# SwiGLU hidden-operand buffer `hcomb`: flattened to fourteen rows per slot, wider row pitch, reordered low halves

A Trainium2 kernel in raw Bass, reviewed for correctness before it was run.

## The reference

~~~python
import math
import jax, jax.numpy as jnp
from jax import lax
import numpy as np
D_MODEL = 1024
BATCH = 1
SEQ = 2048
DEPTH = 1
DEC_BATCH = 1
DEC_SEQ = 32
PAST_LEN = 512
CHUNK = 64
N_META = 16
D_LRU = 1024
LRU_HEADS = 8
LRU_BLOCK = D_LRU // LRU_HEADS
LRU_C = 8.0
CONV_W = 4
D_POOL = 1024
POOL_WINDOWS = (2, 4, 8, 16)
POOL_GROUPS = len(POOL_WINDOWS)
POOL_GROUP = D_POOL // POOL_GROUPS
POOL_MAX = 16
D_FF = ((8 * D_MODEL // 3 + 255) // 256) * 256
D_IN = D_LRU + D_POOL + 2 * D_MODEL
EPS = 1e-6
kernel_name = 'hawk_pool_hybrid_stream_step'
def _rmsnorm(x, g):
    x32 = x.astype(jnp.float32)
    y = x32 * lax.rsqrt(jnp.mean(x32 * x32, axis=-1, keepdims=True) + EPS)
    return (y * g.astype(jnp.float32)).astype(x.dtype)
def _causal_conv(x, prev, w, b):
    T = x.shape[1]
    xe = jnp.concatenate([prev, x], axis=1)
    y = b + w[0] * xe[:, 0:T]
    for k in range(1, CONV_W):
        y = y + w[k] * xe[:, k:k + T]
    return y, xe[:, -(CONV_W - 1):]
def _lin_combine(left, right):
    a_l, b_l = left
    a_r, b_r = right
    return a_l * a_r, a_r * b_l + b_r
def _rg_lru(x, pos, h0, w_r, b_r, w_i, b_i, lam):
    B, T, C = x.shape
    xh = x.reshape(B, T, LRU_HEADS, LRU_BLOCK)
    r = jax.nn.sigmoid(jnp.einsum('bthi,hij->bthj', xh, w_r).reshape(B, T, C) + b_r)
    i = jax.nn.sigmoid(jnp.einsum('bthi,hij->bthj', xh, w_i).reshape(B, T, C) + b_i)
    log_a = LRU_C * r.astype(jnp.float32) * jax.nn.log_sigmoid(lam.astype(jnp.float32))
    a = jnp.exp(log_a)
    mult = jnp.sqrt(-jnp.expm1(2.0 * log_a))
    mult = jnp.where((pos == 0)[None, :, None], 1.0, mult)
    bt = mult * (i * x).astype(jnp.float32)
    bt = bt.at[:, 0].add(a[:, 0] * h0.astype(jnp.float32))
    _, h = lax.associative_scan(_lin_combine, (a, bt), axis=1)
    return h.astype(x.dtype), h[:, -1].astype(x.dtype)
def _pool_mix(x, pos, prev, w_g, scale):
    B, T, C = x.shape
    P = POOL_MAX - 1
    xe_raw = jnp.concatenate([prev, x], axis=1)
    xe = xe_raw.astype(jnp.float32)
    cs = jnp.cumsum(xe, axis=1)
    cs = jnp.concatenate([jnp.zeros_like(cs[:, :1]), cs], axis=1)
    outs = []
    for g, w in enumerate(POOL_WINDOWS):
        lo, hi = g * POOL_GROUP, (g + 1) * POOL_GROUP
        s = cs[:, P + 1:P + 1 + T, lo:hi] - cs[:, P + 1 - w:P + 1 - w + T, lo:hi]
        cnt = jnp.minimum(w, pos + 1).astype(jnp.float32)[None, :, None]
        outs.append(s / cnt)
    pooled = jnp.concatenate(outs, axis=-1)
    d = (pooled - xe[:, P:]).astype(x.dtype).reshape(B, T, POOL_GROUPS, POOL_GROUP)
    y = jnp.einsum('btgi,gij->btgj', d, w_g).reshape(B, T, C) * scale
    return y, xe_raw[:, -P:]
def _mixer(xn, pos, conv_prev, h0, pool_prev, w_in, conv_w, conv_b, w_r, b_r, w_i, b_i,
           lam, pool_w, pool_scale, w_br_a, w_br_b, w_out):
    proj = xn @ w_in
    x_a, x_b, g_a, g_b = jnp.split(proj, [D_LRU, D_LRU + D_POOL, D_LRU + D_POOL + D_MODEL], axis=-1)
    c_a, conv_state = _causal_conv(x_a, conv_prev, conv_w, conv_b)
    y_a, h_last = _rg_lru(c_a, pos, h0, w_r, b_r, w_i, b_i, lam)
    y_b, pool_state = _pool_mix(x_b, pos, pool_prev, pool_w, pool_scale)
    merged = jax.nn.sigmoid(g_a) * (y_a @ w_br_a) + jax.nn.sigmoid(g_b) * (y_b @ w_br_b)
    return merged @ w_out, conv_state, h_last, pool_state
def _swiglu(xn, w_gu, w_down):
    gu = xn @ w_gu
    g, u = jnp.split(gu, [D_FF], axis=-1)
    return (jax.nn.silu(g) * u) @ w_down
def setup_inputs(seed: int = 0) -> dict:
    key = jax.random.key(seed)
    ks = jax.random.split(key, 26)
    f32 = jnp.float32
    nrm = lambda k, s, sc: jax.random.normal(k, s, f32) * sc
    u = jax.random.uniform(ks[10], (DEPTH, D_LRU), f32, 0.9, 0.999)
    a_base = u ** (1.0 / LRU_C)
    lam = jnp.log(a_base) - jnp.log1p(-a_base)
    return {
        'x_prompt': nrm(ks[0], (BATCH, SEQ, D_MODEL), 1.0),
        'x_sample': nrm(ks[1], (DEC_BATCH, DEC_SEQ, D_MODEL), 1.0),
        'state_conv': nrm(ks[2], (DEPTH, DEC_BATCH, CONV_W - 1, D_LRU), 1.0),
        'state_lru': nrm(ks[3], (DEPTH, DEC_BATCH, D_LRU), 0.5),
        'state_pool': nrm(ks[4], (DEPTH, DEC_BATCH, POOL_MAX - 1, D_POOL), 1.0),
        'meta_tokens': nrm(ks[5], (N_META, D_MODEL), 1.0),
        'norm1_g': 1.0 + nrm(ks[6], (DEPTH, D_MODEL), 0.05),
        'w_in': nrm(ks[7], (DEPTH, D_MODEL, D_IN), D_MODEL ** -0.5),
        'conv_w': nrm(ks[8], (DEPTH, CONV_W, D_LRU), CONV_W ** -0.5),
        'conv_b': nrm(ks[9], (DEPTH, D_LRU), 0.01),
        'lam': lam,
        'w_r': nrm(ks[11], (DEPTH, LRU_HEADS, LRU_BLOCK, LRU_BLOCK), LRU_BLOCK ** -0.5),
        'b_r': nrm(ks[12], (DEPTH, D_LRU), 0.01),
        'w_i': nrm(ks[13], (DEPTH, LRU_HEADS, LRU_BLOCK, LRU_BLOCK), LRU_BLOCK ** -0.5),
        'b_i': nrm(ks[14], (DEPTH, D_LRU), 0.01),
        'pool_w': nrm(ks[15], (DEPTH, POOL_GROUPS, POOL_GROUP, POOL_GROUP), POOL_GROUP ** -0.5),
        'pool_scale': 1.0 + nrm(ks[16], (DEPTH, D_POOL), 0.05),
        'w_br_a': nrm(ks[17], (DEPTH, D_LRU, D_MODEL), D_LRU ** -0.5),
        'w_br_b': nrm(ks[18], (DEPTH, D_POOL, D_MODEL), D_POOL ** -0.5),
        'w_out': nrm(ks[19], (DEPTH, D_MODEL, D_MODEL), D_MODEL ** -0.5),
        'norm2_g': 1.0 + nrm(ks[20], (DEPTH, D_MODEL), 0.05),
        'w_gu': nrm(ks[21], (DEPTH, D_MODEL, 2 * D_FF), D_MODEL ** -0.5),
        'w_down': nrm(ks[22], (DEPTH, D_FF, D_MODEL), D_FF ** -0.5),
        'final_g': 1.0 + nrm(ks[23], (D_MODEL,), 0.05),
    }
def reference(x_prompt, x_sample, state_conv, state_lru, state_pool, meta_tokens,
              norm1_g, w_in, conv_w, conv_b, lam, w_r, b_r, w_i, b_i, pool_w, pool_scale,
              w_br_a, w_br_b, w_out, norm2_g, w_gu, w_down, final_g):
    B = x_prompt.shape[0]
    meta = jnp.broadcast_to(meta_tokens[None].astype(x_prompt.dtype), (B, N_META, D_MODEL))
    xp = jnp.concatenate([meta, x_prompt], axis=1)
    xs = x_sample
    Tp, Ts = xp.shape[1], xs.shape[1]
    pos_p = jnp.arange(Tp, dtype=jnp.int32)
    pos_s = PAST_LEN + jnp.arange(Ts, dtype=jnp.int32)
    zconv = jnp.zeros((B, CONV_W - 1, D_LRU), xp.dtype)
    zh = jnp.zeros((B, D_LRU), xp.dtype)
    zpool = jnp.zeros((B, POOL_MAX - 1, D_POOL), xp.dtype)
    cp_l, hp_l, pp_l, cs_l, hs_l, ps_l = [], [], [], [], [], []
    for l in range(DEPTH):
        lw = (w_in[l], conv_w[l], conv_b[l], w_r[l], b_r[l], w_i[l], b_i[l], lam[l],
              pool_w[l], pool_scale[l], w_br_a[l], w_br_b[l], w_out[l])
        mp, c_p, h_p, p_p = _mixer(_rmsnorm(xp, norm1_g[l]), pos_p, zconv, zh, zpool, *lw)
        ms, c_s, h_s, p_s = _mixer(_rmsnorm(xs, norm1_g[l]), pos_s, state_conv[l], state_lru[l],
                                   state_pool[l], *lw)
        xp = xp + mp
        xs = xs + ms
        xp = xp + _swiglu(_rmsnorm(xp, norm2_g[l]), w_gu[l], w_down[l])
        xs = xs + _swiglu(_rmsnorm(xs, norm2_g[l]), w_gu[l], w_down[l])
        cp_l.append(c_p); hp_l.append(h_p); pp_l.append(p_p)
        cs_l.append(c_s); hs_l.append(h_s); ps_l.append(p_s)
    y_prompt = _rmsnorm(xp, final_g)[:, N_META:]
    y_sample = _rmsnorm(xs, final_g)
    return (y_prompt, y_sample, jnp.stack(cp_l), jnp.stack(hp_l), jnp.stack(pp_l),
            jnp.stack(cs_l), jnp.stack(hs_l), jnp.stack(ps_l))
_drawn_inputs = setup_inputs
def setup_inputs(seed=0):
    import zlib
    import numpy as np
    out = dict(_drawn_inputs(seed))
    spreads = {}
    factors = {'b_r': 24.251, 'b_i': 8.0}
    for name, (base, spread) in spreads.items():
        noise = np.random.default_rng([zlib.crc32(name.encode()), seed]).standard_normal(out[name].shape)
        drawn = base * np.exp(spread * noise) if base else spread * noise
        out[name] = __import__('jax').numpy.asarray(drawn.astype(out[name].dtype))
    for name, factor in factors.items():
        out[name] = (out[name] * factor).astype(out[name].dtype)
    return out
~~~

## The kernel before

This version passed the check below.

Parts that the change does not touch are left out, as marked.

~~~python
import itertools
import numpy as np
import concourse.bass as bass
from concourse import mybir
from contextlib import ExitStack
P = 128
D = 1024
KT = D // P
SEQ, META, DEC = 2048, 16, 32
NB = 5
SB = 2
PT = (432, 416, 384, 416, 416)
BW = (432, 416, 416, 416, 416)
LO = (META, 0, 0, 0, 0)
OFF = (0, 432, 848, 1264, 1680)
COLS = 2096
OUT = 2080
W = 432
LW = 416
OW = 448
CH, PH = 3, 15
WINDOWS = (2, 4, 8, 16)
TW = PH + W
FF = 2816
FT = FF // P
PAIRS = FT // 2
EPS = 1e-6
LRU_C = 8.0
RING = 3
RAW = 3
XR = 4
NT = 3
TH = (348, 346, 346)
TO = (0, 696, 1388)
HW = 348
PROD = (1, 2, 6, 5, 7, 3, 4)
ROLE = {1: 0, 6: 0, 7: 0, 4: 0, 2: 1, 5: 2, 3: 2}
OPENS = (1, 5, 2)
ENDS = (4, 3, 2)
COMBO = {1: 0, 3: 1, 5: 2, 7: 3, 6: 4, 2: 5, 4: 6}
PLAIN = {1: 0, 2: 1, 4: 3}
SUMMED = {6: 0, 3: 1, 7: 2, 5: 3}
GROUPS = ((0, 1), (2, 3), (4, 5), (6, 7), (8, 9, 10))
LASTG = len(GROUPS) - 1
GCOL = (0, 1024, 2048, 3072, 4096)
NCH = 3 * PAIRS
CHUNKS = (0, 8, 8, 9, 8)
EARLY = (("xa", 4), ("xa", 7), ("h", 1), ("h", 2), ("h", 3))
PREPARE = {b: EARLY + ((("a", 1), ("a", 4), ("a", 7)) if b == NB - 1 else (("a", 4), ("b", 1), ("b", 4), ("b", 7))) for b in range(1, NB)}
G1, CW0, CB, BR, BI, LAM, PSC, G2, GF = 0, 1, 5, 6, 7, 8, 9, 10, 11
NCST = 12
S_CP, S_CS, S_HP, S_HS, S_PP, S_PS, NST = 0, 3, 6, 7, 8, 23, 38
LATE = ((), (), (), (0, 1), (3,), (4,), (5,), (6,))
THEN = ((), (), (), (2,), (), (), (), ())
QUAD = ((0, 1, 2), (3, 4, 5))
GA = ((1, 2, 3), (4, 5, 6, 7))
GBP = ((0,), (1, 2), (3,), (4, 5))
# ... lines 58 to 91 left out
STEPS = ffn_steps()
LAST_STEPS = ((0, 0), (0, 1), (3, 0), (3, 1), (2, 0), (2, 1), (4, 0), (4, 1), (5, 0), (5, 1), (1, 0), (6, 0), (1, 1), (6, 1))
TAIL = (4, 5, 1, 6)
HALF_SUM = ((6, 0), (6, 1))
# ... lines 96 to 130 left out
ORDER, BANKS, NEEDS = place()
JOB = {name: n for n, name in enumerate(ORDER)}
BANK = dict(zip(ORDER, BANKS))
NEED = dict(zip(ORDER, NEEDS))
MIXED = [BANKS[:JOB[("gu", 0, 0, 0, 0, 0)]].count(q) for q in range(8)]
# ... lines 136 to 143 left out
            elif s in ("xa", "ga", "gb", "a", "xb", "b", "o"):
                out.append((s, b, i))
    for s in range(NT):
        for what, i in STEPS:
            if what == "dn" and dn_units(i) == 14:
                out += [(what, s, i, 2 * k + mp) for k, mp in dn_steps(s, i)]
            else:
                out += [(what, s, i, k) for k in range(7)]
    return out
SLOTS = slot_order()
SLOT = {name: n for n, name in enumerate(SLOTS)}
NS = len(SLOTS)
PARTED = {0: 4, 1: 2}
STORED = [name for name in SLOTS if len(name) == 3 and name[1] == 1 and name[0] != "b"] + [("w", 0, j) for j in range(KT)]
RAWS = {(s, i): n for n, (s, _, i) in enumerate(STORED)}
NSIDE = 4 * NB + 4
NORM_ORDER = (0, 4, 1, 5, 2, 6, 3, 7)
FINISH = {(1, 2): (0,), (1, 3): (1,), (1, 4): (2,), (1, 5): (3,), (2, 0): (4, 5), (2, 1): (6, 7)}
CORDER = (0, 5, 1, 4, 2, 3, 6)
CFROM = {0: 11, 5: 11, 1: 11, 4: 11, 2: 3, 3: 7, 6: 11}
DIFFS = ("T1", "T3", "T2", "T4")
BESIDE_B = {1: (0,), 3: (5,), 5: (1,)}
BESIDE_O = {2: ("T1", "T3"), 3: ("T2",), 4: (4,), 5: (2,), 6: (3,)}
BESIDE_GU = {1: (0,), 4: (5,)}
BESIDE_DN = {1: (1,), 3: ("T1",), 4: ("T3",), 5: ("T2",), 6: (4,), 7: (2,), 8: (3,)}
def slot_end(n):
    name = SLOTS[n]
    if name[0] == "gu":
        return JOB[name[:3] + (0, name[3], 1)] + 1
    if name[0] == "dn":
        k, mp = (name[3], 1) if dn_units(name[2]) == 7 else divmod(name[3], 2)
        return JOB[name[:3] + (mp, k, 1)] + 1
    s, b, i = name
    return JOB[("w", 0, 2 * (i // 2 * 2) + 3) if s == "w" else (s, b, i)] + 1
def slot_width(n):
    name = SLOTS[n]
    return 768 if name[0] == "dn" and dn_units(name[2]) == 14 else KT * P
LANDED = [16 * (n // 4 + 1) for n in range(NS)]
NARROW = SLOT[("b", NB - 1, 0)]
# ... lines 183 to 194 left out
PLACE, PREV = places(16, RING, True)
RELEASE = list(itertools.accumulate(PREV, max))
RAW_PLACE, RAW_PREV = places(12, RAW, False)
RAW_RELEASE = list(itertools.accumulate(RAW_PREV, max))
# ... lines 199 to 220 left out
def build(nc, dx, dwm, dws, dcst, dfix, dst0, graw, draw, dy, dst, fused, sgu, sdn, x1s, ys):
    f32 = mybir.dt.float32
    f32r = mybir.dt.float32r
    ALU = mybir.AluOpType
    ACT = mybir.ActivationFunctionType
    MUL, ADD, SUB = ALU.mult, ALU.add, ALU.subtract
    base = -(-nc.sbuf_base // 64) * 64
    ctx = ExitStack()
    with ctx:
        def sem(name):
            return ctx.enter_context(nc.semaphore(name))
# ... lines 232 to 241 left out
        xring = at(e0 + 14304, "xring", [P, XR, LW])
        work = at(e0, "work", [P, 15, HW])
        a0 = e0 + 21216
        xhi, xlo = at(a0, "xhi", [P, KT, OW], f32r), at(a0 + 14336, "xlo", [P, KT, OW], f32r)
        yhi, ylo = at(a0 + 28672, "yhi", [P, KT, OW], f32r), at(a0 + 43008, "ylo", [P, KT, OW], f32r)
        sring, sraw = at(a0 + 57344, "sring", [P, 2, 2, 4 * P], f32r), at(a0 + 65536, "sraw", [P, 2, 4 * P])
        tbuf = at(a0 + 69632, "tbuf", [P, 3, TW])
        rstd0, rstd1 = at(a0 + 75008, "rstd_n0", [P, W]), at(a0 + 76736, "rstd_n1", [P, LW])
        lac = at(a0 + 78400, "lac", [P, 7, KT])
        ycomb = at(a0 + 1792, "ycomb", [P, 7, 2, 4, HW], f32r)
        m0 = a0 + 79744
        mhi, mlo = at(m0, "mhi", [P, KT, OW], f32r), at(m0 + 14336, "mlo", [P, KT, OW], f32r)
        ga, gb = at(m0 + 28672, "ga", [P, KT, LW]), at(m0 + 41984, "gb", [P, KT, W])
        state = at(m0 + 55808, "state", [P, KT, NST])
        sums = at(m0 + 57024, "sums", [P, 2, LW], f32r)
        main = at(m0 + 61248, "main", [P, KT, LW])
        sq, tot = at(m0 + 74560, "sq", [P, 2, W]), at(m0 + 78016, "tot", [P, W])
        fix = at(m0 + 79744, "fix", [P, 64])
        rstd2 = at(m0 + 80000, "rstd_n2", [P, LW])
        xres = at(m0, "xres", [P, KT, W])
        pbuf = at(m0, "pbuf", [P, 2, 4, 4 * P])
        wextra = at(m0 + 16384, "wextra", [P, 2, KT * P], f32r)
        xacc = at(m0, "xacc", [P, KT, 2 * HW])
        hcomb = at(m0 + 22272, "hcomb", [P, 3, 2, 7, HW], f32r)
        nsq, ntot = at(m0 + 61248, "nsq", [P, 2, 2 * HW]), at(m0 + 66816, "ntot", [P, 2 * HW])
        tailsq, tailsum = at(a0, "tailsq", [P, 8, 2, HW]), at(a0 + 22272, "tailsum", [P, 2, 2, HW])
        nrstd, nsum = at(m0 + 69600, "nrstd", [P, 2 * HW]), at(m0 + 72384, "nsum", [P, 2, 2 * HW], f32r)
        rstd = [rstd0, rstd1, rstd2]
        opnd = [(xhi, xlo), (yhi, ylo)]
        ps = ctx.enter_context(nc.psum_tensor("ps", [P, 8, 512], f32))
        consts_in, tables_in = sem("consts_in"), sem("tables_in")
        x_next, y_kept = [sem(f"x_next{k}") for k in range(XR)], sem("y_kept")
        x_left, x1_kept, x1_in = sem("x_left"), sem("x1_kept"), [sem(f"x1_in{q}") for q in range(8)]
        prep_in, prep_out, prep_step = [sem("prep_in0"), sem("prep_in1")], [sem("prep_out0"), sem("prep_out1")], sem("prep_step")
        y_made, y_in, y_diff, a_hi, a_lo = sem("y_made"), [sem("y_in0"), sem("y_in1"), sem("y_in2")], sem("y_diff"), sem("a_hi"), sem("a_lo")
        silu3, h_mult, h_diff = sem("silu3"), sem("h_mult"), sem("h_diff")
        t_sq, t_sum = sem("t_sq"), sem("t_sum")
        n_sq, n_sum, n_hi, n_lo, n_rstd = sem("n_sq"), sem("n_sum"), sem("n_hi"), sem("n_lo"), sem("n_rstd")
        x_in = [sem(f"x_in{k}") for k in range(KT)]
        raw_in, sraw_in = [sem(f"raw_in{q}") for q in range(4)], [sem("sraw_in0"), sem("sraw_in1")]
        w_hi, w_lo, s_hi, s_lo = sem("w_hi"), sem("w_lo"), sem("s_hi"), sem("s_lo")
        y_stored, y_sent, state_stored = [sem("y_stored0"), sem("y_stored1")], sem("y_sent"), sem("state_stored")
# ... lines 284 to 301 left out
        merged, m_hi, m_lo = sem("merged"), sem("m_hi"), sem("m_lo")
        h_hi, h_lo = sem("h_hi"), sem("h_lo")
        y_done = sem("y_done")
        block = ctx.enter_context(nc.Block())
        def bank(name):
            return ps[:, BANK[name], :]
        def both(name, width):
            first = BANK[name] // 2 * 2
            return ps[:, first:first + 2, 0:width]
        def clear(name):
            return cleared[BANK[name] // 2], NEED[name] + 1
# ... lines 313 to 446 left out
        def _(pool):
# ... lines 448 to 506 left out
            def load_acc(s):
                for n, (k, mp) in enumerate(((0, 0), (0, 1), (2, 0), (2, 1), (3, 0), (3, 1), (6, 0), (6, 1))):
# ... lines 509 to 514 left out
                    pool.dma_start(xacc[:, tile:tile + 2, cols], x1s[tile:tile + 2, :, TO[s] + cols.start:TO[s] + cols.stop]
                                   .rearrange("k p c -> p k c")).then_inc(x1_in[n], 16)
            def quarter(s, kh, h, first, landed):
                cols = slice(TO[s] + h * TH[s], TO[s] + h * TH[s] + TH[s])
                pool.dma_start(work[:, first:first + 4, 0:TH[s]],
# ... lines 520 to 575 left out
            for s in range(NT - 1):
                pool.wait_ge(y_kept, 16 * KT * NB)
                plain_quarters(s + 1)
                pool.wait_ge(h_lo, 4 * PAIRS * (s + 1))
                mixed_quarters(s + 1)
                last_quarter(s + 1)
# ... lines 582 to 586 left out
        def _(pe):
# ... lines 588 to 603 left out
            def hold(name):
                if NEED[name]:
                    pe.wait_ge(cleared[BANK[name] // 2], NEED[name])
                else:
                    for q in range(2):
                        pe.wait_ge(drained[BANK[name] + q], MIXED[BANK[name] + q])
            def product(out, wh, wl, c, xh, xl, first, last, chain=False):
                for q, (wt, x) in enumerate(((wh, xh), (wh, xl), (wl, xh))):
                    mm = nc.tensor.matmul(out, wt[:, c * P:(c + 1) * P], x, start=(first and q == 0), stop=(last and q == 2), skip_group_check=chain)
                return mm
            def full(name, x, before=()):
                s, b, i = name
                xh, xl = x
                wh, wl = weights(SLOT[name]) if SLOT[name] not in PARTED else (ring(SLOT[name])[:, 0, :], ring(SLOT[name])[:, 1, :])
                free(name)
                cols = slice(0, BW[b]) if s in ("xa", "xb") else live(b)
                out = bank(name)[:, 0:cols.stop - cols.start]
                for k in range(KT):
                    for sm, v in dict(before).get(k, ()):
                        pe.wait_ge(sm, v)
                    if SLOT[name] in PARTED:
                        weights_part(SLOT[name], k)
                    mm = product(out, wh, wl, k, xh[:, k, cols], xl[:, k, cols], k == 0, k == KT - 1)
                mm.then_inc(ready, 1)
            def column_sum(name):
                kind, b, _ = name
# ... lines 630 to 650 left out
            def tail_sum(h):
# ... lines 652 to 660 left out
                for q in (6, 7):
                    pe.wait_ge(t_sq, q + 1)
                    for j in range(2):
                        mm = nc.tensor.matmul(out, ones[:].bitcast(f32), tailsq[:, q, j, 0:w], start=False, stop=q == 7 and j == 1)
                mm.then_inc(ready, 1)
            def gate_up(s, p):
                for k, prod in enumerate(PROD):
                    wh, wl = weights(SLOT[("gu", s, p, k)])
                    c = COMBO[prod]
                    if p == 0:
# ... lines 671 to 673 left out
                    for v in range(2):
                        out = bank(("gu", s, p, 0, k, v))[:, 0:TH[s]]
                        for j in range(4):
                            mm = product(out, wh, wl, 4 * v + j, ycomb[:, c, 0, j, 0:TH[s]], ycomb[:, c, 1, j, 0:TH[s]],
                                         j == 0 and prod in OPENS, j == 3 and prod in ENDS, True)
                        mm.then_inc(ready, 1)
                    if (p, k) == (0, 5):
                        if s:
                            half_sums(s - 1)
                        else:
                            column_sum(("n2", NB - 1, 0))
            def down(s, g):
                n, width = s * PAIRS + GROUPS[g][-1] + 1, len(GROUPS[g])
                def part(k, mp, terms):
                    wh, wl = weights(SLOT[("dn", s, g, k if width == 2 else 2 * k + mp)])
                    c, first = COMBO[PROD[k]], 4 * mp if width == 2 else 0
                    for v in range(2):
                        out = bank(("dn", s, g, mp, k, v))[:, 0:TH[s]]
                        for t in terms:
                            z = GROUPS[g][t] % 3
                            mm = product(out, wh, wl, first + width * v + t, hcomb[:, z, 0, c, 0:TH[s]], hcomb[:, z, 1, c, 0:TH[s]],
                                         t == 0 and PROD[k] in OPENS, t == width - 1 and PROD[k] in ENDS, True)
                        if terms[-1] == width - 1:
                            mm.then_inc(ready, 1)
                steps = dn_steps(s, g)
                if width == 3:
                    pe.wait_ge(h_hi, 4 * n - 4)
                    pe.wait_ge(h_lo, 4 * n - 4)
                    for k, mp in steps[:4]:
                        hold(("dn", s, g, mp, k, 0))
                        part(k, mp, (0, 1))
                pe.wait_ge(h_hi, 4 * n)
                pe.wait_ge(h_lo, 4 * n)
                for i, (k, mp) in enumerate(steps):
                    if width == 3 and i < 4:
                        part(k, mp, (2,))
                    else:
                        hold(("dn", s, g, mp, k, 0))
                        part(k, mp, tuple(range(width)))
                    if s == NT - 1 and g == LASTG and (k, mp) in HALF_SUM:
                        tail_sum(1 - mp)
            def gates(b, p):
                wh, wl = side(side_unit(b, p))
                ch, cl = y_of(b)
                for j in range(2):
# ... lines 719 to 721 left out
                    for q, s in enumerate(("gr", "gi")):
                        free((s, b, h))
                        product(bank((s, b, h))[:, 0:BW[b]], wh, wl, 2 * j + q, ch[:, h, 0:BW[b]], cl[:, h, 0:BW[b]],
                                True, True).then_inc(ready, 1)
            def fuse(g):
                ph, pl = side(g)
                (ah, al), (bh, bl) = weights(SLOT[("w", 0, 2 * g)]), weights(SLOT[("w", 0, 2 * g + 1)])
                for q in range(4):
                    name, half = ("w", 0, 4 * g + q), slice(512 * (q % 2), 512 * (q % 2) + 512)
                    free(name)
                    product(bank(name), ph, pl, q // 2, ah[:, half], al[:, half], True, False)
                    product(bank(name), ph, pl, 2 + q // 2, bh[:, half], bl[:, half], False, True).then_inc(ready, 1)
            pe.wait_ge(setup, 1)
            for _ in range(10):
# ... lines 736 to 783 left out
        def _(act):
            A = nc.scalar.activation
# ... lines 786 to 794 left out
            def part_hi(n, q):
# ... lines 796 to 799 left out
                cols = part_cols(n, q)
                A(ring(n)[:, 0, cols], raw_of(n)[:, cols], ACT.Copy).then_inc(w_hi if q == PARTED[n] - 1 else first_hi, 1)
            def split_side(v):
                act.wait_ge(sraw_in[v % 2], 16 * (v // 2 + 1))
                if v >= 2:
                    act.wait_ge(ready, side_end(v - 2))
                A(sring[:, v % 2, 0, :], sraw[:, v % 2, :], ACT.Copy).then_inc(s_hi, 1)
            def ahead(b, s, i):
                for n in splits_after(SLOT[(s, b, i)]):
# ... lines 809 to 823 left out
            def sum_part(kind, b):
                act.wait_ge(sq_summed, sq_index(kind, b, 7) + 1)
                if sum_index(kind, b):
                    done(sum_before(kind, b))
                A(sums[:, 0, :], tot[:, 0:LW], ACT.Copy).then_inc(sum_hi, 1)
            def root(name, q):
                kind, b, _ = name
# ... lines 831 to 839 left out
            def normed(b, k):
                act.wait_ge(xr_done, (b - 1) * KT + k + 1)
                A(x_of(b)[0][:, k, 0:LW], tmp[:, 4 + k % 2, 0:LW], ACT.Copy, scale=cst[:, G1, k:k + 1]).then_inc(xn_hi, 1)
                if k < XR:
                    stream(b, k + XR)
                elif b < NB - 1:
                    stream(b + 1, k - XR)
            def conv_in(b, h):
# ... lines 848 to 857 left out
                out = bank(name)
                A(t[:, CH:CH + pt], out[:, 0:pt], ACT.Copy).then_inc(xa_t, 1)
                if b == SB:
                    A(t[:, 2 * CH + pt:2 * CH + pt + DEC], out[:, pt:pt + DEC], ACT.Copy).then_inc(xa_t, 1)
                A(gb[:, h, 0:BW[b]], out[:, 0:BW[b]], ACT.Identity, bias=cst[:, CB, h:h + 1],
                  scale=cst[:, CW0 + 3, h:h + 1]).then_inc(drained[BANK[name]], 1)
            def conv_out(b, h):
                act.wait_ge(tap, upto(b, h + 1, 3, 6))
                A(y_of(b)[0][:, h, 0:BW[b]], gb[:, h, 0:BW[b]], ACT.Copy).then_inc(c_hi, 1)
            def sigmoid(name, out, made):
                b, k = name[1:]
# ... lines 869 to 874 left out
            def heads(b, p):
# ... lines 876 to 899 left out
                for j in range(2):
                    h = 2 * p + j
                    act.wait_ge(scanned, upto(b, h + 1, 1, 2))
                    A(y_of(b)[0][:, h, 0:bw], tmp[:, 4 * j, 0:bw], ACT.Copy).then_inc(ya_hi, 1)
            def fused_ahead(g):
                ahead(0, "w", 2 * g)
                ahead(0, "w", 2 * g + 1)
                split_side(g + 2)
            def fused_out(g):
                for q in range(4 * g, 4 * g + 4):
                    done(("w", 0, q))
                    if q >= 6:
                        act.wait_ge(fused_saved[q % 6], 16 * (q // 6))
                    A(chunk(q), bank(("w", 0, q)), ACT.Copy).then_inc(drained[BANK[("w", 0, q)]], 1)
            def quad(q):
                for j in range(4):
# ... lines 916 to 949 left out
                for j in range(4):
                    h = 4 * q + j
                    act.wait_ge(scanned, h + 1)
                    A(y_of(0)[0][:, h, 0:W], part(j, 0), ACT.Copy).then_inc(ya_hi, 1)
                    if j == 0:
                        ahead(0, "ga", 6 if q else 3)
# ... lines 956 to 967 left out
            def window_in(b, k):
# ... lines 969 to 977 left out
                if b == SB:
                    A(t[:, PH:PH + pt], out[:, 0:pt], ACT.Copy).then_inc(xb_t, 1)
                    A(t[:, 2 * PH + pt:2 * PH + pt + DEC], out[:, pt:pt + DEC], ACT.Copy).then_inc(drained[BANK[name]], 1)
                else:
                    A(t[:, PH:PH + pt], out[:, 0:pt], ACT.Copy).then_inc(drained[BANK[name]], 1)
            def window_out(b, k):
                pt, d = PT[b], tmp[:, 4 * (k % 2) + 2, :]
                act.wait_ge(d_done, b * KT + k + 1)
                A(y_of(b)[0][:, k, 0:pt], d[:, PH:PH + pt], ACT.Copy).then_inc(d_hi, 1)
                if b == SB:
                    A(y_of(b)[0][:, k, pt:pt + DEC], d[:, 2 * PH + pt:2 * PH + pt + DEC], ACT.Copy).then_inc(d_hi, 1)
            def operand_hi(s, c):
                w, q = TH[s], CORDER.index(c)
# ... lines 991 to 996 left out
                else:
                    act.wait_ge(y_diff, 4 * s + {4: 3, 2: 1, 3: 2, 6: 4}[c])
                A(ycomb[:, c, 0, :, 0:w], work[:, CFROM[c]:CFROM[c] + 4, 0:w], ACT.Copy).then_inc(a_hi, 1)
            def operands(s, plan, at):
                for c in plan.get(at, ()):
                    if c not in DIFFS:
                        operand_hi(s, c)
            def tap_out(s, p, k, first):
                name = gu(s, p, k)
                done(name)
                A(work[:, first:first + 8:7, 0:TH[s]], both(name, TH[s]), ACT.Copy).then_inc(cleared[BANK[name] // 2], 1)
            def norm_square(s, i):
                n, w, m = KT * s + i, 2 * TH[s], NORM_ORDER[i]
# ... lines 1010 to 1013 left out
            def norm_part(s):
                act.wait_ge(n_sum, KT * (s + 1))
                A(nsum[:, 0, 0:2 * TH[s]], ntot[:, 0:2 * TH[s]], ACT.Copy).then_inc(n_hi, 1)
            def norm_root(s):
                w = TH[s]
# ... lines 1019 to 1021 left out
            def gate_up(s, p):
                n, w, z = s * PAIRS + p, TH[s], p % 3
                for k in range(7):
                    if k == 0:
                        if p == 0:
                            act.wait_ge(a_lo, 7 * s + 6)
                        else:
                            act.wait_ge(h_mult, n)
                            act.wait_ge(h_lo, 4 * n - 3)
                        tap_out(s, p, 0, 0)
                        if s and p == 1:
# ... lines 1033 to 1041 left out
                    elif k == 5:
                        if p == PAIRS - 1:
                            ahead_of("gu", s, p, 5)
                        act.wait_ge(*clear(gu(s, p, 5)))
                        A(work[:, 0:3, 0:w], work[:, 0:3, 0:w], ACT.Silu).then_inc(silu3, 1)
                    if p == 0 and k < 4:
                        for i in (2 * k, 2 * k + 1):
# ... lines 1049 to 1057 left out
                    if p == PAIRS - 1 and s < NT - 1:
                        operands(s + 1, BESIDE_GU, k)
                    if k < 5 or k == 5 and p < PAIRS - 1:
                        ahead_of("gu", s, p, k)
                name = gu(s, p, 6, 0)
                done(name)
                act.wait_ge(h_lo, 4 * n)
                A(work[:, 6, 0:w], bank(name)[:, 0:w], ACT.Silu).then_inc(cleared[BANK[name] // 2], 1)
                if s == 0 and p == 1:
                    act.wait_ge(state_stored, 16)
                elif s == 0 and p == 2:
                    act.wait_ge(y_kept, 16 * KT * NB)
                elif p == 2:
                    act.wait_ge(y_done, KT * s)
                rest = splits_after(SLOT[("gu", s, p, 6)])
                if p == PAIRS - 1:
                    split_hi(rest[0])
                act.wait_ge(h_mult, n + 1)
                A(hcomb[:, z, 0, 0:2, 0:w], work[:, 7:10:2, 0:w], ACT.Copy).then_inc(h_hi, 1)
                if p == PAIRS - 1:
                    split_hi(rest[1])
                act.wait_ge(h_diff, 3 * n + 2)
                A(hcomb[:, z, 0, 2:5, 0:w], work[:, 3:6, 0:w], ACT.Copy).then_inc(h_hi, 1)
                if p < PAIRS - 1:
                    ahead_of("gu", s, p, 6)
                act.wait_ge(cleared[BANK[name] // 2], NEED[name] + 2)
                A(hcomb[:, z, 0, 5, 0:w], work[:, 10, 0:w], ACT.Copy).then_inc(h_hi, 1)
                act.wait_ge(h_diff, 3 * n + 3)
                A(hcomb[:, z, 0, 6, 0:w], work[:, 6, 0:w], ACT.Copy).then_inc(h_hi, 1)
            def tail_square(k, mp):
                w = TH[-1]
                n = [step for step in LAST_STEPS if step[0] in TAIL].index((k, mp))
                tile, half = part_of(PROD[k], 2 * mp)
                act.wait_ge(*clear(dn(NT - 1, LASTG, mp, k)))
                A(tailsq[:, n, :, 0:w], xacc[:, tile:tile + 2, half * w:half * w + w], ACT.Square).then_inc(t_sq, 1)
            def tail_root(h):
                w, name = TH[-1], ("n3", NT - 1, h)
                done(name)
                A(nrstd[:, h * w:h * w + w], bank(name)[:, 0:w], ACT.Sqrt, bias=epsc[:, 0:1],
                  scale=1.0 / D).then_inc(cleared[BANK[name] // 2], 1)
            def last_down():
                s, g = NT - 1, LASTG
                for at, (k, mp) in enumerate(LAST_STEPS):
                    ahead_of("dn", s, g, 2 * k + mp)
                    if at == 2:
                        A(warm[:], epsc[:], ACT.Sqrt)
                    if (k, mp) == (1, 1):
# ... lines 1105 to 1115 left out
            for k in range(KT):
                act.wait_ge(x_in[k], 16)
                A(xhi[:, k, 0:W], xres[:, k, :], ACT.Copy, scale=cst[:, G1, k:k + 1]).then_inc(xn_hi, 1)
                if k in (1, 3, 5):
                    part_hi(0, k // 2 + 1)
# ... lines 1121 to 1131 left out
            for b in range(NB):
# ... lines 1133 to 1216 left out
                for m in range(KT):
                    act.wait_ge(merged, n8 + m + 1)
                    A(merged_of(b)[0][:, m, live(b)], ga[:, m, :], ACT.Copy).then_inc(m_hi, 1)
                    if b == NB - 1:
                        operands(0, BESIDE_B, m)
# ... lines 1222 to 1252 left out
        def _(dve):
            V = nc.vector
            def done(name):
                dve.wait_ge(ready, JOB[name] + 1)
            def square_sum(kind, b, m):
# ... lines 1258 to 1260 left out
                if m == 0:
                    V.tensor_copy(tot[:, 0:width], sq[:, n % 2, 0:width]).then_inc(sq_summed, 1)
                else:
                    dve.wait_ge(sq_summed, n)
                    V.tensor_tensor(tot[:, 0:width], tot[:, 0:width], sq[:, n % 2, 0:width], ADD).then_inc(sq_summed, 1)
            def sum_rest(kind, b):
                dve.wait_ge(sum_hi, sum_index(kind, b) + 1)
# ... lines 1268 to 1272 left out
            def invert(name, q):
                b = name[1]
                width = LW if q else W
                dve.wait_ge(*drain(name))
                V.reciprocal(rstd[q][:, 0:width], rstd[q][:, 0:width]).then_inc(rstd_done[q], 1)
                dve.wait_ge(rstd_done[q], b if q == 1 else b + 1)
            def normalize(b, k):
# ... lines 1280 to 1434 left out
            def window(b, k):
# ... lines 1436 to 1454 left out
                for q in range(g + 1):
# ... lines 1456 to 1458 left out
                    first = 2 * span - 1
                    V.tensor_tensor(out[:, first:width], src[:, first:width], src[:, first - span:width - span], ADD).then_inc(wsum, 1)
                    src, span = out, 2 * span
                dve.wait_ge(wsum, sums + g + 1)
# ... lines 1463 to 1465 left out
                d = tmp[:, 4 * j + 2, :]
                V.scalar_tensor_tensor(d[:, PH:width], src[:, PH:width], 1.0 / WINDOWS[g], t[:, PH:width], MUL, SUB).then_inc(d_done, 1)
            def window_lo(b, k):
                pt, d = PT[b], tmp[:, 4 * (k % 2) + 2, :]
# ... lines 1470 to 1521 left out
            def finish(s, i):
                w, m = 2 * TH[s], NORM_ORDER[i]
                dve.wait_ge(n_rstd, 2 * s + 2)
                V.scalar_tensor_tensor(xacc[:, m, 0:w], xacc[:, m, 0:w], cst[:, GF, m:m + 1], nrstd[:, 0:w], MUL, MUL).then_inc(y_done, 1)
            def add_out(s, p, k, first, made):
                name, c = gu(s, p, k), work[:, first:first + 8:7, 0:TH[s]]
                done(name)
                dve.wait_ge(*clear(gu(s, p, made)))
# ... lines 1530 to 1546 left out
                elif (p, k) == (1, 0):
                    if s:
                        norm_invert(s - 1, 0)
                    else:
                        invert_half(0)
                elif (p, k) == (1, 1):
                    if s:
                        norm_invert(s - 1, 1)
                    else:
                        invert_half(1)
                        dve.wait_ge(rstd_done[2], NB + 1)
                for i in FINISH.get((p, k), ()):
                    if s:
                        finish(s - 1, i)
                    else:
                        make_y(NB - 1, i)
            def gate_up(s, p):
                n, w, z = s * PAIRS + p, TH[s], p % 3
                hl = hcomb[:, z, 1, :, 0:w]
                hh = hcomb[:, z, 0, :, 0:w]
                early = p == PAIRS - 1
                rest = splits_after(SLOT[("gu", s, p, 6)])
                for k in range(7):
                    if (k or not after_gu(s, "gu", p)) and not (early and k == 6):
                        ahead_of("gu", s, p, k)
                    beside(s, p, k)
                    if k == 1:
                        add_out(s, p, 1, 0, 0)
                    elif k == 4:
                        add_out(s, p, 4, 2, 3)
                    elif k == 5:
                        add_out(s, p, 5, 1, 2)
                        if early:
                            ahead_of("gu", s, p, 6)
                        dve.wait_ge(*clear(gu(s, p, 5)))
                        dve.wait_ge(silu3, n + 1)
                        V.tensor_tensor(work[:, 7:10, 0:w], work[:, 7:10, 0:w], work[:, 0:3, 0:w], MUL).then_inc(h_mult, 1)
                        dve.wait_ge(h_mult, n + 1)
                        V.tensor_tensor(work[:, 3:5, 0:w], work[:, 8:10, 0:w], work[:, 7:9, 0:w], SUB).then_inc(h_diff, 1)
                        dve.wait_ge(h_diff, 3 * n + 1)
                        V.tensor_tensor(work[:, 5, 0:w], work[:, 9, 0:w], work[:, 3, 0:w], SUB).then_inc(h_diff, 1)
                    if p == PAIRS - 1 and s < NT - 1:
                        operands(s + 1, BESIDE_GU, k)
                if not early:
                    dve.wait_ge(h_hi, 4 * n + 1)
                    V.tensor_tensor(hl[:, 0:2, :], work[:, 7:10:2, 0:w], hh[:, 0:2, :].bitcast(f32), SUB).then_inc(h_lo, 1)
                name = gu(s, p, 6)
                done(name)
                dve.wait_ge(*clear(name))
                V.tensor_tensor(work[:, 10, 0:w], bank(name)[:, 0:w], work[:, 6, 0:w], MUL).then_inc(cleared[BANK[name] // 2], 1)
                dve.wait_ge(cleared[BANK[name] // 2], NEED[name] + 2)
                dve.wait_ge(h_diff, 3 * n + 2)
                V.tensor_tensor(work[:, 6, 0:w], work[:, 10, 0:w], work[:, 5, 0:w], SUB).then_inc(h_diff, 1)
                if early:
                    split_lo(rest[0])
                    dve.wait_ge(h_hi, 4 * n + 1)
                    V.tensor_tensor(hl[:, 0:2, :], work[:, 7:10:2, 0:w], hh[:, 0:2, :].bitcast(f32), SUB).then_inc(h_lo, 1)
                    split_lo(rest[1])
                dve.wait_ge(h_hi, 4 * n + 2)
                V.tensor_tensor(hl[:, 2:5, :], work[:, 3:6, 0:w], hh[:, 2:5, :].bitcast(f32), SUB).then_inc(h_lo, 1)
                if not early:
                    for q in rest:
                        split_lo(q)
                if early or not before_dn(s, p):
                    hidden_rest(s, p)
            def hidden_rest(s, p):
                n, w, z = s * PAIRS + p, TH[s], p % 3
                hl, hh = hcomb[:, z, 1, :, 0:w], hcomb[:, z, 0, :, 0:w]
                dve.wait_ge(h_hi, 4 * n + 3)
                V.tensor_tensor(hl[:, 5, :], work[:, 10, 0:w], hh[:, 5, :].bitcast(f32), SUB).then_inc(h_lo, 1)
                dve.wait_ge(h_hi, 4 * n + 4)
                V.tensor_tensor(hl[:, 6, :], work[:, 6, 0:w], hh[:, 6, :].bitcast(f32), SUB).then_inc(h_lo, 1)
            def add_down(s, g, k, mp):
                name, w = dn(s, g, mp, k), TH[s]
                tile, half = part_of(PROD[k], 2 * mp)
                out = xacc[:, tile:tile + 2, half * w:half * w + w]
                done(name)
                if k in (1, 4, 5):
                    dve.wait_ge(*clear(dn(s, g, mp, {1: 0, 4: 3, 5: 2}[k])))
                elif g:
                    dve.wait_ge(*clear(dn(s, g - 1, mp, {0: 1, 2: 5, 3: 4, 6: 6}[k])))
                elif k in (0, 2, 3, 6):
                    dve.wait_ge(x1_in[2 * (0, 2, 3, 6).index(k) + mp], 16 * (s + 1))
                V.tensor_tensor(out, both(name, w), out, ADD).then_inc(cleared[BANK[name] // 2], 1)
            def split_lo(n):
                dve.wait_ge(w_hi, n + 1)
                name, c = SLOTS[n], slot_width(n)
                if name[0] == "w":
                    V.scalar_tensor_tensor(ring(n)[:, 1, :], raw_of(n), cst[:, PSC, name[2]:name[2] + 1],
                                           ring(n)[:, 0, :].bitcast(f32), MUL, SUB).then_inc(w_lo, 1)
# ... lines 1637 to 1651 left out
            def ahead_of(*name):
                for n in splits_after(SLOT[name] - 1) if SLOT[name] else [RING]:
                    split_lo(n)
            def tail_add(h, q, first=None):
                w = TH[-1]
                out = tailsum[:, h, :, 0:w]
                dve.wait_ge(t_sq, q + 1)
                if first is None:
                    V.tensor_tensor(out, out, tailsq[:, q, :, 0:w], ADD).then_inc(t_sum, 1)
                else:
                    V.tensor_tensor(out, tailsq[:, first, :, 0:w], tailsq[:, q, :, 0:w], ADD).then_inc(t_sum, 1)
            def tail_fold(h):
                w = TH[-1]
# ... lines 1665 to 1852 left out
def kernel(x_prompt, x_sample, state_conv, state_lru, state_pool, meta_tokens, norm1_g, w_in, conv_w, conv_b,
# ... lines 1854 to 1856 left out
    A = np.asarray
# ... lines 1858 to 1890 left out
    ins = [nc.dram_tensor(k, v.shape, f32, kind="ExternalInput").ap() for k, v in arrays.items()]
    dy = nc.dram_tensor("dy", (KT, P, NB * LW), f32, kind="ExternalOutput").ap()
    dst = nc.dram_tensor("dst", (P, KT, NST), f32, kind="ExternalOutput").ap()
    fused = nc.dram_tensor("fused", (KT, P, D), f32, kind="Internal").ap()
    sgu = nc.dram_tensor("sgu", graw.shape, f32, kind="Internal").ap()
    sdn = nc.dram_tensor("sdn", draw.shape, f32, kind="Internal").ap()
    x1s = nc.dram_tensor("x1s", (KT, P, NB * LW), f32, kind="Internal").ap()
    ys_ = nc.dram_tensor("ys", (KT, P, NB * LW), f32, kind="Internal").ap()
# ... lines 1899 to 1904 left out
    st = A(r["dst"]).transpose(2, 1, 0).reshape(NST, D)
    def rows_of(first, n):
        return np.ascontiguousarray(st[first:first + n])[None, None]
    return (np.ascontiguousarray(yp), np.ascontiguousarray(ys),
# ... lines 1909 to 1911 left out
~~~

## The change

The three-slot buffer that feeds the down projection is changed from `[P, 3, 2, 7, HW]` to `[P, 3, 14, HT]`, with rows padded from 348 to 352 floats so that each row takes a whole multiple of 64 bytes. The seven high parts fill rows 0 to 6. The low parts fill rows 7 to 13, with combination 6 first, and the table `HLO` gives the row for each combination. The ScalarE copies, the VectorE subtractions and the TensorE operand reads move to the new indices, while all waits and increments stay as they were.

~~~diff
--- before.py
+++ after.py
@@ -32,8 +32,9 @@
 NT = 3
 TH = (348, 346, 346)
 TO = (0, 696, 1388)
 HW = 348
+HT = 352
 PROD = (1, 2, 6, 5, 7, 3, 4)
 ROLE = {1: 0, 6: 0, 7: 0, 4: 0, 2: 1, 5: 2, 3: 2}
 OPENS = (1, 5, 2)
 ENDS = (4, 3, 2)
@@ -158,8 +159,9 @@
 RAWS = {(s, i): n for n, (s, _, i) in enumerate(STORED)}
 NSIDE = 4 * NB + 4
 NORM_ORDER = (0, 4, 1, 5, 2, 6, 3, 7)
 FINISH = {(1, 2): (0,), (1, 3): (1,), (1, 4): (2,), (1, 5): (3,), (2, 0): (4, 5), (2, 1): (6, 7)}
+HLO = (8, 9, 10, 11, 12, 13, 7)
 CORDER = (0, 5, 1, 4, 2, 3, 6)
 CFROM = {0: 11, 5: 11, 1: 11, 4: 11, 2: 3, 3: 7, 6: 11}
 DIFFS = ("T1", "T3", "T2", "T4")
 BESIDE_B = {1: (0,), 3: (5,), 5: (1,)}
@@ -261,9 +263,9 @@
         xres = at(m0, "xres", [P, KT, W])
         pbuf = at(m0, "pbuf", [P, 2, 4, 4 * P])
         wextra = at(m0 + 16384, "wextra", [P, 2, KT * P], f32r)
         xacc = at(m0, "xacc", [P, KT, 2 * HW])
-        hcomb = at(m0 + 22272, "hcomb", [P, 3, 2, 7, HW], f32r)
+        hcomb = at(m0 + 22272, "hcomb", [P, 3, 14, HT], f32r)
         nsq, ntot = at(m0 + 61248, "nsq", [P, 2, 2 * HW]), at(m0 + 66816, "ntot", [P, 2 * HW])
         tailsq, tailsum = at(a0, "tailsq", [P, 8, 2, HW]), at(a0 + 22272, "tailsum", [P, 2, 2, HW])
         nrstd, nsum = at(m0 + 69600, "nrstd", [P, 2 * HW]), at(m0 + 72384, "nsum", [P, 2, 2 * HW], f32r)
         rstd = [rstd0, rstd1, rstd2]
@@ -690,9 +692,9 @@
                     for v in range(2):
                         out = bank(("dn", s, g, mp, k, v))[:, 0:TH[s]]
                         for t in terms:
                             z = GROUPS[g][t] % 3
-                            mm = product(out, wh, wl, first + width * v + t, hcomb[:, z, 0, c, 0:TH[s]], hcomb[:, z, 1, c, 0:TH[s]],
+                            mm = product(out, wh, wl, first + width * v + t, hcomb[:, z, c, 0:TH[s]], hcomb[:, z, HLO[c], 0:TH[s]],
                                          t == 0 and PROD[k] in OPENS, t == width - 1 and PROD[k] in ENDS, True)
                         if terms[-1] == width - 1:
                             mm.then_inc(ready, 1)
                 steps = dn_steps(s, g)
@@ -1072,19 +1074,19 @@
                 rest = splits_after(SLOT[("gu", s, p, 6)])
                 if p == PAIRS - 1:
                     split_hi(rest[0])
                 act.wait_ge(h_mult, n + 1)
-                A(hcomb[:, z, 0, 0:2, 0:w], work[:, 7:10:2, 0:w], ACT.Copy).then_inc(h_hi, 1)
+                A(hcomb[:, z, 0:2, 0:w], work[:, 7:10:2, 0:w], ACT.Copy).then_inc(h_hi, 1)
                 if p == PAIRS - 1:
                     split_hi(rest[1])
                 act.wait_ge(h_diff, 3 * n + 2)
-                A(hcomb[:, z, 0, 2:5, 0:w], work[:, 3:6, 0:w], ACT.Copy).then_inc(h_hi, 1)
+                A(hcomb[:, z, 2:5, 0:w], work[:, 3:6, 0:w], ACT.Copy).then_inc(h_hi, 1)
                 if p < PAIRS - 1:
                     ahead_of("gu", s, p, 6)
                 act.wait_ge(cleared[BANK[name] // 2], NEED[name] + 2)
-                A(hcomb[:, z, 0, 5, 0:w], work[:, 10, 0:w], ACT.Copy).then_inc(h_hi, 1)
+                A(hcomb[:, z, 5, 0:w], work[:, 10, 0:w], ACT.Copy).then_inc(h_hi, 1)
                 act.wait_ge(h_diff, 3 * n + 3)
-                A(hcomb[:, z, 0, 6, 0:w], work[:, 6, 0:w], ACT.Copy).then_inc(h_hi, 1)
+                A(hcomb[:, z, 6, 0:w], work[:, 6, 0:w], ACT.Copy).then_inc(h_hi, 1)
             def tail_square(k, mp):
                 w = TH[-1]
                 n = [step for step in LAST_STEPS if step[0] in TAIL].index((k, mp))
                 tile, half = part_of(PROD[k], 2 * mp)
@@ -1561,10 +1563,9 @@
                     else:
                         make_y(NB - 1, i)
             def gate_up(s, p):
                 n, w, z = s * PAIRS + p, TH[s], p % 3
-                hl = hcomb[:, z, 1, :, 0:w]
-                hh = hcomb[:, z, 0, :, 0:w]
+                hl, hh = hcomb[:, z, 8:14, 0:w], hcomb[:, z, 0:7, 0:w]
                 early = p == PAIRS - 1
                 rest = splits_after(SLOT[("gu", s, p, 6)])
                 for k in range(7):
                     if (k or not after_gu(s, "gu", p)) and not (early and k == 6):
@@ -1610,13 +1611,13 @@
                 if early or not before_dn(s, p):
                     hidden_rest(s, p)
             def hidden_rest(s, p):
                 n, w, z = s * PAIRS + p, TH[s], p % 3
-                hl, hh = hcomb[:, z, 1, :, 0:w], hcomb[:, z, 0, :, 0:w]
+                hl, hh = hcomb[:, z, 7:14, 0:w], hcomb[:, z, 0:7, 0:w]
                 dve.wait_ge(h_hi, 4 * n + 3)
-                V.tensor_tensor(hl[:, 5, :], work[:, 10, 0:w], hh[:, 5, :].bitcast(f32), SUB).then_inc(h_lo, 1)
+                V.tensor_tensor(hl[:, 6, :], work[:, 10, 0:w], hh[:, 5, :].bitcast(f32), SUB).then_inc(h_lo, 1)
                 dve.wait_ge(h_hi, 4 * n + 4)
-                V.tensor_tensor(hl[:, 6, :], work[:, 6, 0:w], hh[:, 6, :].bitcast(f32), SUB).then_inc(h_lo, 1)
+                V.tensor_tensor(hl[:, 0, :], work[:, 6, 0:w], hh[:, 6, :].bitcast(f32), SUB).then_inc(h_lo, 1)
             def add_down(s, g, k, mp):
                 name, w = dn(s, g, mp, k), TH[s]
                 tile, half = part_of(PROD[k], 2 * mp)
                 out = xacc[:, tile:tile + 2, half * w:half * w + w]
~~~

## The check

The check is the build for the chip, then a run in the instruction-level simulator with its race detector on. The run must end, and the outputs must be finite and agree with the reference within bounds. The ways it can end:

A. it passes
B. a data race: two accesses to the same memory (SBUF, PSUM or DRAM) that nothing orders, a PSUM bank conflict among them
C. a semaphore race: a wait that different increments can meet, or an increment or clear that is not ordered with a wait and can change what the wait sees
D. deadlock or hang: instructions wait on each other for ever, whether the build finds the cycle, the simulator stops, or the run times out
E. NaN or inf turns up in an output or on the way
F. wrong values: finite, but they differ from the reference by more than the check allows
G. a read of memory that was never written or still holds another tile's data, or an access out of bounds
H. the build refuses the kernel: no space, an operand or instruction that the hardware rules do not allow, or a check of the builder such as low-precision accumulation
I. the chip stops the program with an error

## The review, before the run

**Index mapping.** This is consistent.
- In `gate_up`, `hl` is rows 8:14. `hl[:, 0:2]` is rows 8 and 9 (combinations 0 and 1), and `hl[:, 2:5]` is rows 10 to 12 (2 to 4).
- In `hidden_rest`, `hl` is rows 7:14. `hl[:, 6]` is row 13 (combination 5) and `hl[:, 0]` is row 7 (combination 6).
- `HLO = (8, 9, 10, 11, 12, 13, 7)` agrees with both, and the high rows are unchanged. Shapes match and every row that PE reads is written.

**Semaphore counts.** There are still four `h_hi` and four `h_lo` increments per pair. The waits `4 * n - 4`, `4 * n` and `4 * n - 3` keep their meaning, so no new deadlock is seen.

**Space.** The buffer grows from 58464 to 59136 bytes per partition and now ends at m0+81408. `rstd2` already reaches m0+81664, so there is no overflow.

**Aliasing.** `hcomb` shares bytes with many tensors, and the protecting waits are chosen per slot.
- Old slots: z0 22272–41760, z1 41760–61248, z2 61248–80736. Slot 2 began exactly where `main` and `nsq` begin (m0+61248).
- New slots: z0 22272–41984, z1 41984–61696, z2 61696–81408. Slot 1 now runs 448 bytes into `main` and `nsq`.
- Row 13 of slot 1 starts at 41984 + 13·1408 = 60288. With `TH[0]` = 348 its written bytes end at 61680. The last 432 bytes lie on `main[:, 0, 0:108]`.

**Slot 0** now ends exactly at the end of `ga`. `ga` is finished with before the FFN, so this is safe.

**Slot 2 against `rstd2`, `main`, `sq`, `tot`.** ACT waits for `y_kept, 16 * KT * NB` before its first write at s = 0, p = 2. VectorE's writes there follow through `h_hi`. This is safe.

**Slot 1 against `nsq`, s ≥ 1.** The squares are written in p = 0 after `tap_out` has waited for `gu(s, 0, 0)`. That job should follow the previous slice's last down products on PE. They are summed before `norm_part`'s wait on `n_sum`, which precedes `h_hi` at p = 1. This appears safe.

**Slot 1 against `state`.** ACT waits for `state_stored` at s = 0, p = 1. This is safe.

**Slot 1 against `main`, s = 0, p = 1.** This deserves the least trust.
- `FINISH` places `make_y(NB - 1, 0)` at (1, 2), and tiles 1 to 7 follow up to (2, 1). The results go to `ys` by DMA and are counted in `y_kept`.
- The body of `make_y` is not shown. The old wait on `y_kept` before overwriting slot 2 strongly suggests that the DMA reads y in place from `main`.
- At the end of the same pair, `hidden_rest(0, 1)` runs `V.tensor_tensor(hl[:, 6, :], work[:, 10, 0:w], hh[:, 5, :]...)`. It writes row 13 over the first 108 columns of tile 0.
- Its wait is `h_hi` ≥ 4·1 + 3 = 7. The ACT chain behind that includes only `state_stored` for p = 1.
- The `y_kept` wait comes one pair later. ACT reaches it only after `act.wait_ge(h_lo, 4 * n)` with n = 2, which needs all eight low writes, the offending one included. So that wait cannot order the write after the DMA.
- Pool's wait on `y_kept` guards the loads for the next slice and does not gate VectorE here.
- The Trainium skill's "DMA: Bandwidth & Descriptors" page makes the full completion semaphore the ordering a kernel author has. No wait on it stands before this write.

The DMA has most of a pair's time to finish, so the values might survive. The read of `main[:, 0]` and the VectorE write are still unordered, which a race detector should report.

**Numerics.** The arithmetic is unchanged.

Chances: A 0.15, B 0.75, C 0.01, D 0.01, E 0.01, F 0.03, G 0.02, H 0.02, I 0.00.

Forecast: B

## The result

The version failed with a data race.

~~~text
RaceCondition: Single-core race (core 0)
WRITE(hcomb_86) without proper synchronization with prior op READ(main_77) that updates y_kept to 528, but this WRITE only waited on y_kept >= 512. The prior op is SDMA packets on SWDGE queue 0 (qPoolDynamic) engines 0,1,2,3,4,5,6,7,8,9,10,11,12,13,14,15 (#193 on engine 0).
Prior Instruction I-2160 :  PL DMACopy wait:S[y_made]>=33 out=[dt.float32@ys_set+1664:[[2080, 128], [1, 416]]] in=[dt.float32@main_77_set:[[3328, 128], [1, 416]]] queue=qPoolDynamic mode=Copy oob_is_err=True cce_op=AluOpType.bypass single_packet=False ant_dge_precooked=False  update:S[y_kept]+=16
Current Instruction I-27789 : DVE TensorTensor wait:S[h_hi]>=7 out=[dt.float32r@hcomb_86_set+9504:[[14784, 128], [1, 348]]] in=[dt.float32@work_59_set+3480:[[5220, 128], [1, 348]], dt.float32@hcomb_86_set+6688:[[14784, 128], [1, 348]]] op=AluOpType.subtract  update:S[h_lo]++1
~~~

## The repair

A later version passed the same check. Against the failing version:

~~~diff
--- before.py
+++ after.py
@@ -244,36 +244,36 @@
         xring = at(e0 + 14304, "xring", [P, XR, LW])
         work = at(e0, "work", [P, 15, HW])
         a0 = e0 + 21216
         xhi, xlo = at(a0, "xhi", [P, KT, OW], f32r), at(a0 + 14336, "xlo", [P, KT, OW], f32r)
         yhi, ylo = at(a0 + 28672, "yhi", [P, KT, OW], f32r), at(a0 + 43008, "ylo", [P, KT, OW], f32r)
         sring, sraw = at(a0 + 57344, "sring", [P, 2, 2, 4 * P], f32r), at(a0 + 65536, "sraw", [P, 2, 4 * P])
         tbuf = at(a0 + 69632, "tbuf", [P, 3, TW])
         rstd0, rstd1 = at(a0 + 75008, "rstd_n0", [P, W]), at(a0 + 76736, "rstd_n1", [P, LW])
         lac = at(a0 + 78400, "lac", [P, 7, KT])
+        fix = at(a0 + 78720, "fix", [P, 64])
         ycomb = at(a0 + 1792, "ycomb", [P, 7, 2, 4, HW], f32r)
         m0 = a0 + 79744
         mhi, mlo = at(m0, "mhi", [P, KT, OW], f32r), at(m0 + 14336, "mlo", [P, KT, OW], f32r)
         ga, gb = at(m0 + 28672, "ga", [P, KT, LW]), at(m0 + 41984, "gb", [P, KT, W])
         state = at(m0 + 55808, "state", [P, KT, NST])
         sums = at(m0 + 57024, "sums", [P, 2, LW], f32r)
-        main = at(m0 + 61248, "main", [P, KT, LW])
-        sq, tot = at(m0 + 74560, "sq", [P, 2, W]), at(m0 + 78016, "tot", [P, W])
-        fix = at(m0 + 79744, "fix", [P, 64])
-        rstd2 = at(m0 + 80000, "rstd_n2", [P, LW])
+        main = at(m0 + 61952, "main", [P, KT, LW])
+        sq, tot = at(m0 + 75264, "sq", [P, 2, W]), at(m0 + 78720, "tot", [P, W])
+        rstd2 = at(m0 + 80512, "rstd_n2", [P, LW])
         xres = at(m0, "xres", [P, KT, W])
         pbuf = at(m0, "pbuf", [P, 2, 4, 4 * P])
         wextra = at(m0 + 16384, "wextra", [P, 2, KT * P], f32r)
         xacc = at(m0, "xacc", [P, KT, 2 * HW])
         hcomb = at(m0 + 22272, "hcomb", [P, 3, 14, HT], f32r)
-        nsq, ntot = at(m0 + 61248, "nsq", [P, 2, 2 * HW]), at(m0 + 66816, "ntot", [P, 2 * HW])
+        nsq, ntot = at(m0 + 61952, "nsq", [P, 2, 2 * HW]), at(m0 + 67584, "ntot", [P, 2 * HW])
         tailsq, tailsum = at(a0, "tailsq", [P, 8, 2, HW]), at(a0 + 22272, "tailsum", [P, 2, 2, HW])
-        nrstd, nsum = at(m0 + 69600, "nrstd", [P, 2 * HW]), at(m0 + 72384, "nsum", [P, 2, 2 * HW], f32r)
+        nrstd, nsum = at(m0 + 76032, "nrstd", [P, 2 * HW]), at(m0 + 70400, "nsum", [P, 2, 2 * HW], f32r)
         rstd = [rstd0, rstd1, rstd2]
         opnd = [(xhi, xlo), (yhi, ylo)]
         ps = ctx.enter_context(nc.psum_tensor("ps", [P, 8, 512], f32))
         consts_in, tables_in = sem("consts_in"), sem("tables_in")
         x_next, y_kept = [sem(f"x_next{k}") for k in range(XR)], sem("y_kept")
         x_left, x1_kept, x1_in = sem("x_left"), sem("x1_kept"), [sem(f"x1_in{q}") for q in range(8)]
         prep_in, prep_out, prep_step = [sem("prep_in0"), sem("prep_in1")], [sem("prep_out0"), sem("prep_out1")], sem("prep_step")
         y_made, y_in, y_diff, a_hi, a_lo = sem("y_made"), [sem("y_in0"), sem("y_in1"), sem("y_in2")], sem("y_diff"), sem("a_hi"), sem("a_lo")
         silu3, h_mult, h_diff = sem("silu3"), sem("h_mult"), sem("h_diff")
~~~

## Which parts matter

Each of these was run through the same check:

- only the part of the repair at lines 253 to 253 (from `ycomb = at(a0 + 1792, "ycomb", [P, 7, 2, 4, HW], f32r)`) of the failing version: failed with a data race, as before
- only the part of the repair at lines 268 to 270 (from `nsq, ntot = at(m0 + 61248, "nsq", [P, 2, 2 * HW]), at(m0 + 66816, "nto`) of the failing version: failed with a data race, as before
- the repair without its part at lines 259 to 262 (from `main = at(m0 + 61248, "main", [P, KT, LW])`) of the failing version: failed with a data race, as before
- the repair without its part at lines 268 to 270 (from `nsq, ntot = at(m0 + 61248, "nsq", [P, 2, 2 * HW]), at(m0 + 66816, "nto`) of the failing version: failed with a data race ("RaceCondition: Single-core race (core 0) / WRITE(nrstd_91) without proper synchronization with prior op READ(hcomb_86) which is PE instruction #15393, but this WRITE is only synchronized with PE instructions through #15374. / Prior Instruction I-19627 :  PE Matmult wait:S[w_lo]>=645 out=[dt.float32@ps_set+1024:[[4096, 128], [1, 346]]] in=[dt.float32r@hcomb_86_set+11968:[[14784, 128], [1, 346]], dt.float32r@wlast_50_set:[[6144, 128], [1, 128]]] start_tensor_calc=False stop_tensor_calc=False tile_size=(128, 128) tile_position=(0, 0) ")

## Why

**The fault.** The new pitch moved the slots of `hcomb`, while the tensors laid over the same bytes stayed in place. A slot grew from 14 · 348 · 4 = 19488 bytes to 14 · 352 · 4 = 19712. Slot 1 had ended at m0+61248, exactly where `main` begins. It now ends at m0+61696.

**The report.**
- The write is at element 9504 = 4928 + 13 · 352, which is slot 1, row 13. Its `hcomb` input 6688 = 4928 + 5 · 352 is row 5 of that slot, and its `work` input 3480 = 10 · 348 is row 10. It is `hl[:, 6, :]` in `hidden_rest`. Its wait `S[h_hi]>=7` is 4n + 3 with n = 1, so s = 0, p = 1.
- In bytes the write covers m0+60288 to 61680. The last 432 bytes are `main[:, 0, 0:108]`.
- The reader is the store of `main` tile 0. `ys_set+1664` is 4 · 416, block 4. `y_made>=33` is 4 · 8 + 1, and its completion brings `y_kept` to 33 · 16 = 528.
- VectorE was ordered only after `y_kept >= 512`, the first four blocks. ScalarE's `act.wait_ge(y_kept, 16 * KT * NB)` stands at p = 2, after `act.wait_ge(h_lo, 4 * n)` with n = 2. That wait already needs this write, so it cannot come before it.

**The repair.** `main = at(m0 + 61952, ...)` starts 256 bytes past slot 1's end, so the two no longer share bytes. Slot 2 still overlies `main`, under the existing wait at p = 2. This is a cure by layout. `sq`, `tot` and `rstd2` move up with `main`. `tot` then ends at 80448, over the old `fix` at 79744, so `fix` goes to a0+78720. The runs agree: the `fix` line alone, the `nsq`/`nrstd` lines alone, and the repair without the `main` group all keep the race.

**A second race.** Leaving out only lines 268 to 270 gives another report, on `nrstd`. The PE read at 11968 = 9856 + 6 · 352 is slot 2, row 6, bytes m0+70144 to 71528. The old `nrstd` covers 69600 to 72384.

The printed code fits `tail_root(1)`, which writes bytes 70984 to 72368. In code order it waits for `tail_sum(1)`, which follows step (6, 0). Then comes (1, 1), with 2 · 3 · 3 = 18 matmuls, then (6, 1). If only matmuls are numbered there, 15374 + 18 + 1 = 15393 is the first matmul of (6, 1), which reads pair 8's row 6.

In the old pitch that row ended at 61248 + 6 · 1392 + 1384 = 70984, where this half of `nrstd` begins. The failing version has the same `hcomb` and `nrstd` lines, so by this reading it holds this race too, behind the first.

The repaired `nrstd`, 76032 to 78816, lies over slot 2's rows 10 to 12. Those are the low parts for k = 3, 4 and 2, which `LAST_STEPS` reads before (6, 0). That also is a cure.

**The row order.** The order and `HLO` stay in the passing version and cause neither reported overlap. They do put combination 6's low part in slot 2's row 7, at 71552 to 72936, which the old second half of `nrstd` also touches.

**Not settled.** The body of `make_y`, where VectorE's 512 came from, and whether `nsq`, `ntot` and `nsum` had to move for any reason except making room are not shown. The second writer's instruction is not printed.

## On a chip

It could do harm: if VectorE's write landed before the store had read `main`, low parts would go into `ys` as columns 0 to 107 of tile 0 in block 4, with no error raised. The Trainium skill's "DMA: Bandwidth & Descriptors" page leaves the completion semaphore as the ordering, and the code has no such wait before this write. How often the write would win is not shown; the store has most of a pair's time.

## The review in hindsight

The review was right in letter, place and mechanism. The deciding step was to recompute all three slot ranges under the new pitch, which gave "Slot 1 now runs 448 bytes into `main` and `nsq`". It then put row 13 at 60288 to 61680 and saw that the `y_kept` wait at p = 2 sits behind `h_lo` ≥ 8, so it cannot order the write. The report confirms the row, the tile and the wait `h_hi` ≥ 7.

There is one real flaw. The review says that `hcomb` "shares bytes with many tensors", but for slot 2 it tests only "`rstd2`, `main`, `sq`, `tot`" and closes with "This is safe." `nsq`, `ntot`, `nrstd`, `nsum` and `fix` were not checked there.

The printed code would have pointed to the second race, though the call of `tail_root` is not shown. `nrstd` at m0+69600 with its second half at 70984, and slot 2's row 6 moving from 69600–70984 to 70144–71528, now overlap. `LAST_STEPS` still has (6, 1) to run after `tail_sum(1)`. The run of the repair without lines 268 to 270 shows a race between a write of `nrstd` and a read of that row.

The review's judgement that slot 1 against `nsq` "appears safe" was not tested on its own.

## What to carry to other kernels

When the pitch or size of a tensor placed by hand changes, recompute the byte range of every slot and row and compare it with every tensor placed over the same bytes. Waits chosen for the old boundaries do not move with the rows: here `main` began exactly where an old slot ended, half of `nrstd` began exactly where an old row's written bytes ended, and each gave a race. After finding one overlap, go on through the list, since the first report can hide a second. A wait protects a reused region only if it comes before the first write there, and a wait on a DMA's semaphore before its source is overwritten must be for that DMA's full completion count. Where several DMAs in flight share the semaphore, check that a later one's increments cannot fill that count early.
